# Two-layer transformer trunk: attention mixers and a sixteen-expert mixture feed-forward

A Trainium2 kernel in Tile, and a series of changes to it. Each change is traced through the code, then its result is given.

The kernel runs two layers, each an attention mixer followed by a mixture of 16 experts, on 256 tokens of width 1024 that stay in `xT`. Weights stream by DMA on the SP queue, those of `load` in program order, into tagged buffers; `todo`, `held`, `free`, `spent` and `issue` decide in the code which tag each half of a weight takes. `moe` walks eight pairs of experts: TensorE gathers up to 64 tokens per expert, multiplies and scatters through PSUM banks, while ScalarE and VectorE move the results out. Tokens above that capacity go through a conditional block whose loop calls `spill` for every expert. Semaphores and slots come from the scheduler: a tile takes its slot at its first write, and its release depends on all of its accesses.

## The inputs

The reference program's inputs, by name, type and shape:

~~~text
x: float32 [1, 256, 1024]
c: float32 [1, 1024]
positions: int32 [1, 256]
ada_w: float32 [2, 1024, 6144]
ada_b: float32 [2, 6144]
norm1_g: float32 [2, 1024]
w_in: float32 [2, 1024, 4768]
hg_lb_logits: float32 [2, 512]
hg_norm_g: float32 [2, 512]
q_norm_g: float32 [2, 384]
w_q_up: float32 [2, 384, 768]
kv_norm_g: float32 [2, 256]
w_kv_up: float32 [2, 256, 1024]
w_br_a: float32 [2, 512, 1024]
w_br_b: float32 [2, 512, 1024]
w_out: float32 [2, 1024, 1024]
norm2_g: float32 [2, 1024]
w_router: float32 [1024, 16]
router_bias: float32 [16]
w_gate: float32 [2, 16, 1024, 512]
w_up: float32 [2, 16, 1024, 512]
w_down: float32 [2, 16, 512, 1024]
final_g: float32 [1024]
~~~

## The kernel

This version passes the check below. Parts that the changes do not touch are left out, as marked.

~~~python
from contextlib import ExitStack
import numpy as np
import concourse.bass as bass
import concourse.tile as tile
from concourse import mybir
from concourse._compat import with_exitstack
F32 = mybir.dt.float32
F32R = mybir.dt.float32r
U8 = mybir.dt.uint8
BF16 = mybir.dt.bfloat16
I32 = mybir.dt.int32
AF = mybir.ActivationFunctionType
ALU = mybir.AluOpType
AX = mybir.AxisListType
ENG = mybir.EngineType
P = 128
T = 256
NT = T // P
D = 1024
J = D // P
DEPTH = 2
EPS = 1e-6
HEADS = 4
LEVELS = (1, 2, 4, 8, 16, 32, 64)
MH = 8
NOPE = 64
ROPE = 32
DQK = NOPE + ROPE
MV = 64
QL = 384
KVL = 256
E = 16
NG = 4
CAP = 64
F = 512
FJ = F // P
IN_COLS = 4768
C_Q, C_F, C_V, C_HG, C_CQ, C_KV, C_KR, C_G = 0, 512, 1024, 1536, 2048, 2432, 2688, 2720
N_LAT = QL + KVL + ROPE
NW = 4
SEC = 8192
HALF = SEC // 2
QUART = SEC // 4
QD = D // 4
BIG = 1e30
MAGIC = 12582912.0
INV2PI = 0.15915494309189535
PI2_A, PI2_B, PI2_C = 6.28125, 0.0019350051879882812, 3.019916e-07
PI_F = 3.1415925
_VEC = [("ident", P), ("iota", CAP), ("mb", 1), ("swap", P), ("inv", 1), ("sgn", 1), ("four", 1), ("lt4", 16),
# ... lines 51 to 53 left out
_AT = {}
for _n, _w in _VEC:
    _AT[_n] = (sum(w for m, w in _VEC[:len(_AT)]), _w)
N_VEC = sum(w for _, w in _VEC)
N_MSK = P * (len(LEVELS) + 2)
SECTIONS = ("qf", "vg", "ga", "gb", "br", "out")
def _constants():
# ... lines 61 to 63 left out
    c["iota"] = np.tile(1 + np.arange(CAP), (P, 1))
# ... lines 65 to 72 left out
    c["lt4"] = np.tile((k[None, :] < k[:, None]).reshape(1, 16), (P, 1))
# ... lines 74 to 79 left out
def _rows(w, lead=0):
    *a, r, n = w.shape
    k = r // P
    w = w.reshape(*a, k, P, n)
    return np.moveaxis(w, -2, -3)
def _lay_out(v):
    parts, msk = _constants()
    def cols(a):
        a = a.reshape(-1, P)
        return a.T
# ... lines 90 to 98 left out
    def pick(*spans):
        return np.concatenate([w_in[..., a:b] for a, b in spans], axis=-1)
# ... lines 101 to 114 left out
    we = np.empty((DEPTH, E // 2, 3, P, SEC), np.float32)
    for i, n in enumerate(("w_gate", "w_up", "w_down")):
        w = _rows(v[n])
        w = w.reshape(DEPTH, E // 2, 2, *w.shape[2:])
        w = w.transpose(0, 1, 3, 4, 2, 5)
        if i == 2:
            w = w.reshape(DEPTH, E // 2, P, FJ, 2, 4, 256).transpose(0, 1, 2, 5, 3, 4, 6)
        we[:, :, i] = w.reshape(DEPTH, E // 2, P, SEC)
    xT = np.moveaxis(v["x"][0].reshape(T, J, P), 0, 2).transpose(1, 0, 2)
    d = {"x": xT, "pos": v["positions"], "vec": vec, "msk": msk, "lat": lat, "wb": wb,
         "wq": wq, "wkv": wkv.reshape(DEPTH, P, -1), "ada": ada,
         "adat": adat, "crow": v["c"], "we": we}
    return {k: np.ascontiguousarray(a) for k, a in d.items()}
def _ap(t, dims):
    return bass.AP(tensor=t.tensor, offset=t.offset, ap=[t.ap[0]] + [list(d) for d in dims])
@with_exitstack
def trunk(ctx: ExitStack, tc: tile.TileContext, x, pos, vec_in, msk_in, lat_in, wb, wq_in, wkv_in, ada_in, adat_in, crow_in, we,
          out, stop=None):
    nc = tc.nc
    pe, ve, ac, gp = nc.tensor, nc.vector, nc.scalar, nc.gpsimd
    one = ctx.enter_context(tc.tile_pool(name="one", bufs=1))
    wk = ctx.enter_context(tc.tile_pool(name="wk", bufs=1))
    ps = ctx.enter_context(tc.tile_pool(name="ps", bufs=8, space=bass.MemoryType.PSUM))
    uid = [0]
    def nm(s):
        uid[0] += 1
        return f"{s}_{uid[0]}"
    def bank():
        return ps.tile([P, 512], F32, tag="bank", name=nm("bank"))
    def t2(name, shape=None, dt=F32):
        return wk.tile(shape or [P, 2, T], dt, tag="t2", bufs=6, name=nm(name))
    def solo(tag, shape, dt=F32):
        return wk.tile(shape, dt, tag=tag, bufs=1, name=nm(tag))
    def mm(o, l, r, start, stop):
        pe.matmul(o, l, r, start=start, stop=stop)
    size = {t: HALF for t in ("A0", "A1", "B0", "B1", "C0", "C1", "x0", "x1")}
    size.update(r0=QUART, r1=QUART, hA=QUART, n8=QUART, vm=QUART // 2, attn=QUART // 2)
    free = set(size) - {"vm", "attn", "hA"}
    blocked = {"C0", "C1", "x0", "x1"}
    held = {}
    def load(o, src):
        tc.keep_in_program_order(nc.sync.dma_start(o, src))
    def fetch(key, tag, src, at=0, cuts=1):
        assert tag in free, (key, tag)
        free.discard(tag)
        n = src.shape[-1]
        t = wk.tile([P, size[tag]], F32, tag=tag, bufs=1, name=nm("_".join(map(str, key)) + tag))
        o = t if len(src.shape) == 2 else t.rearrange("p (q n) -> p q n", n=n)
        for c in range(cuts):
            c = slice(c * n // cuts, (c + 1) * n // cuts)
            load(o[..., c], src[..., c])
        held.setdefault(key, []).append((at, t, tag))
    vec = one.tile([P, N_VEC], F32, name="vec")
    nc.sync.dma_start(vec, vec_in)
    def v_(name, i=0, n=None):
        o, w = _AT[name]
        return vec[:, o + i:o + (i + n if n else w)]
    crow = one.tile([P, D], F32, name="crow")
    nc.sync.dma_start(crow, bass.AP(tensor=crow_in.tensor, offset=crow_in.offset, ap=[[0, P], [1, D]]))
    xT = one.tile([P, J, T], F32, name="xT")
    nc.sync.dma_start(xT, x)
    posi = solo("vm", [P, T], I32)
    nc.sync.dma_start(posi, bass.AP(tensor=pos.tensor, offset=pos.offset, ap=[[0, P], [1, T]]))
    msk = one.tile([P, len(LEVELS) + 1, P], U8, name="msk")
    ident, swap = v_("ident"), v_("swap")
    first = {(i, q): wk.tile([P, HALF], F32, tag=t, bufs=1, name=f"first{i}{q}")
             for i, q, t in ((1, 0, "B1"), (0, 0, "B0"), (1, 2, "C0"), (0, 2, "x0"))}
    def first_load(h):
        for q in (h, h + 1):
            for i in (1, 0):
                nc.sync.dma_start(first[i, h][:, (q - h) * QUART:(q - h + 1) * QUART], ada_in[i, q])
    first_load(0)
    ada_at = {0: [(0, 2), (0, 3), (0, 4), (0, 5), (1, 0), (1, 1)], 1: [(1, 2), (1, 3), (1, 4), (1, 5)]}
    todo, atodo, layer = [], [], [-1]
    for l in range(DEPTH):
        todo.append([("sec", l, n, h) for n in ("lat",) + SECTIONS for h in range(2)])
        todo.append([("moe", l, p, i, h) for p in range(E // 2) for i in range(3) for h in range(2)
                     if (p, i, h) not in ((0, 2, 1), (1, 1, 1))])
    def issue():
        while todo and not todo[0]:
            todo.pop(0)
        for n, part in enumerate(todo[:2]):
            while part:
                key = part[0]
                if key[0] == "sec":
                    tags = ("A0", "A1", "B0") if key[2] in ("lat", "qf") else ("A0", "A1")
                elif key[1] > layer[0] or n and todo[0] and (todo[0][0][0] == "moe" or todo[0][0][2] in ("lat", "qf")):
                    break
                else:
                    tags = ("B0", "B1", "C0", "C1", "x0", "x1") + (() if n and todo[0] else ("A0", "A1"))
                s = [t for t in tags if t in free and t not in blocked]
                if not s:
                    break
                part.pop(0)
                if key[0] == "sec":
                    _, l, name, h = key
                    fetch(key, s[0], lat_in[l, h] if name == "lat" else wb[l, SECTIONS.index(name), h],
                          cuts=4 if key == ("sec", 1, "lat", 0) else 1)
                    if key == ("sec", 0, "lat", 0):
                        first_load(2)
                else:
                    _, l, p, i, h = key
                    fetch(key[:4], s[0], we[l, p, i][:, h * HALF:(h + 1) * HALF], h * HALF,
                          cuts=(1 if p < E // 2 - 1 else 4 if (i, h) in ((1, 1), (2, 1)) else 2))
            if part and part[0][0] == "moe":
                break
        while atodo:
            s = [t for t in ("r0", "r1") if t in free]
            if not s:
                break
            key = atodo.pop(0)
            fetch(key, s[0], adat_in[key[1:]])
    def early(l):
        at = HALF
        for t in ("vm", "attn", "r1"):
            free.add(t)
            fetch(("moe", l, 0, 2), t, we[l, 0, 2][:, at:at + size[t]], at)
            at += size[t]
    def late(l):
        free.add("hA")
        for q, t in enumerate(("n8", "hA")):
            at = HALF + q * QUART
            fetch(("moe", l, 1, 1), t, we[l, 1, 1][:, at:at + QUART], at)
    def take(*key):
        return held[key][0][1]
    def done(*key):
        free.update(tag for _, _, tag in held.pop(key))
        issue()
    again, used_up = {}, {}
    def spent(l, p, i, j):
        for e in list(held["moe", l, p, i]):
            at, t, tag = e
            n = t.shape[1]
            if not at <= j * 1024 < at + n:
                continue
            if p == 0 and n == HALF:
                if tag not in again:
                    again[tag] = todo[0].pop(0)
                _, a, b, c, h = again[tag]
                q = slice(j * 1024 - at, (j + 1) * 1024 - at)
                load(t[:, q], we[a, b, c][:, h * HALF:(h + 1) * HALF][:, q])
            used_up[tag] = used_up.get(tag, 0) + 1024
            if used_up[tag] == n:
                del used_up[tag]
                held["moe", l, p, i].remove(e)
                if tag in again:
                    _, a, b, c, h = again.pop(tag)
                    held.setdefault(("moe", a, b, c), []).append((h * HALF, t, tag))
                else:
                    free.add(tag)
        issue()
    def own(*tags):
        for t in tags:
            assert t in free, t
            blocked.add(t)
    def disown(*tags):
        blocked.difference_update(tags)
        issue()
    def section(l, name):
        def cols(k, c):
            w = take("sec", l, name, c // 512).rearrange("p (k n) -> p k n", k=J)
            return w[:, k:k + 4, c % 512:c % 512 + P]
        return cols
    def expert(l, p, i, o):
        at, t, _ = max((x for x in held["moe", l, p, i] if x[0] <= o), key=lambda x: x[0])
        return t, o - at
    one1 = one.tile([P, 1], F32, name="one1")
    gp.memset(one1, 1.0)
    ones = one1.to_broadcast([P, P])
    epsb = one.tile([P, 1], F32, name="epsb")
    gp.memset(epsb, EPS)
    one1b = one.tile([P, 1], BF16, name="one1b")
    gp.memset(one1b, 1.0)
    onesb = one1b.to_broadcast([P, P])
    ca = one.tile([P, J], F32, name="ca")
    ac.activation(ca, v_("c"), AF.Silu)
    ac.activation(crow, crow, AF.Silu)
    mod = [one.tile([P, 6, J], F32, name=f"mod{l}") for l in range(DEPTH)]
    def ada_sum(l, s, q, w, part):
        b = bank()
        for j in range(J):
            g = 32 * (j % 4)
            op = pe.matmul(b[g:g + 32, :QD], ca[:, j:j + 1].to_broadcast([P, 32]), w[:, j * QD:(j + 1) * QD],
                           start=j < 4, stop=j >= 4, tile_position=(0, g))
            if j == 0:
                tc.keep_in_program_order(op)
        ac.copy(part, b[:, :QD])
        return l, s, q, part, v_("four")
    def ada_finish(l, s, q, part, col):
        b = bank()
        for j in range(2):
            mm(b[:, j:j + 1], part[:, j * P:(j + 1) * P], col, True, True)
        ve.tensor_add(mod[l][:, s, 2 * q:2 * q + 2], b[:, :2], v_("adab", (l * 6 + s) * J + 2 * q, 2))
# ... lines 308 to 321 left out
    def warm(col, func=AF.Sqrt):
        w = wk.tile([P, 1], F32, tag="warm", bufs=2, name=nm("warm"))
        ac.activation(w, col, func, bias=epsb, scale=0.0)
    def square_sum(b, q):
        sq = t2("sq")
        ac.activation(sq, xT[:, 2 * q:2 * q + 2, :], AF.Square)
        for i in range(2):
            mm(b[:, :T], ones, sq[:, i, :], q + i == 0, q + i == 4)
    def rstd(b):
        r = t2("rstd", [P, T])
        ac.activation(r, b[:, :T], AF.Sqrt, bias=epsb, scale=1.0 / D)
        ve.reciprocal(r, r)
        return r
    def normed(b):
        r = rstd(b)
        hs = []
        for j in range(0, J, 2):
            hs.append(t2("h"))
            ve.tensor_mul(hs[-1], xT[:, j:j + 2, :], r.unsqueeze(1).to_broadcast([P, 2, T]))
        return hs
    def split(hi, lo, src, eng=ve):
        return ac.copy(hi, src), eng.tensor_tensor(lo, src, hi, ALU.subtract)
    lb = one.tile([P, 2, HEADS], F32, name="lb")
    oml = one.tile([P, 2, HEADS], F32, name="oml")
    tri = one.tile([P, P], BF16, name="tri")
    cosT = one.tile([P, T], F32, name="cosT")
    sinT = one.tile([P, T], F32, name="sinT")
# ... lines 349 to 380 left out
    def masks():
        trif, mskf = t2("trif", [P, P]), solo("vm", [P, len(LEVELS) + 1, P])
        nc.sync.dma_start(trif, msk_in[:, N_MSK - P:])
        nc.sync.dma_start(mskf, msk_in[:, :N_MSK - P].rearrange("p (n t) -> p n t", t=P))
        gp.tensor_copy(tri, trif)
        gp.tensor_copy(msk, mskf)
# ... lines 387 to 391 left out
    def first_mod(h, modulate):
        last = None
        for q in (h, h + 1):
            for i in (1, 0):
                part = wk.tile([P, QD], F32, tag="acc", bufs=2, name=nm("part"))
# ... lines 397 to 405 left out
    def mixer(l, hs, after):
# ... lines 407 to 413 left out
        HG, GQ = (wk.tile([P, HALF], F32, tag=t, bufs=1, name=nm(t)) for t in ("C0", "C1"))
# ... lines 415 to 418 left out
        QK = GQ[:, 2048:4096].rearrange("p (a h t) -> p a h t", a=2, h=HEADS)
# ... lines 420 to 423 left out
        a = wk.tile([P, J], F32, tag="acol", bufs=2, name=nm("acol"))
        n1g = v_("n1g", l * J, J)
        def scale_col(js):
            ve.scalar_tensor_tensor(a[:, js], sc1[:, js], 1.0, n1g[:, js], op0=ALU.add, op1=ALU.mult)
        def scaled(j, r):
            h = t2("h")
            for i in range(2):
                k = j + i
                ve.scalar_tensor_tensor(h[:, i, :], xT[:, k, :], a[:, k:k + 1], r, op0=ALU.mult, op1=ALU.mult)
                ac.activation(hh[:, k, :], h[:, i, :], AF.Identity, bias=sh1[:, k:k + 1])
                ve.scalar_tensor_tensor(hl[:, k, :], h[:, i, :], sh1[:, k:k + 1], hh[:, k, :],
                                        op0=ALU.add, op1=ALU.subtract)
        def modulate(j):
            js, h = slice(j, j + 2), hs[j // 2]
            scale_col(js)
            for i in range(2):
                k = j + i
                ac.activation(hh[:, k, :], h[:, i, :], AF.Identity, bias=sh1[:, k:k + 1], scale=a[:, k:k + 1])
                ve.tensor_scalar(h[:, i, :], h[:, i, :], a[:, k:k + 1], sh1[:, k:k + 1], op0=ALU.mult, op1=ALU.add)
            ve.tensor_tensor(hl[:, js, :], h, hh[:, js, :], ALU.subtract)
        aside = []
        def tick():
            for g in list(aside):
                if next(g, aside) is aside:
                    aside.remove(g)
        W = solo("x1", [P, NW, 2, 4, P], F32R)
        unit = [0]
        def wunit(src, eng=ve):
            u = unit[0] % NW
            unit[0] += 1
            v = [W[:, u, i] for i in range(2)]
            if src.shape[1] < 4:
                v = [a.rearrange("p k n -> p (k n)").rearrange("p (k n) -> p k n", k=2) for a in v]
            if len(src.shape) == 4:
                split(*(a.rearrange("p k (d n) -> p k d n", d=4) for a in v), src)
            else:
                for op in split(*v, src, eng):
                    if eng is gp:
                        tc.keep_in_program_order(op)
            tick()
            return v
        def product(w, x, k0, o, first, last):
            wh, wl = w
            for k in range(4):
                for q, (a, b) in enumerate(((wh, x[0]), (wh, x[1]), (wl, x[0]))):
                    pe.matmul(o, a[:, k, :], b[:, k0 + k, :], start=first and k == 0 and q == 0,
                              stop=last and k == 3 and q == 2)
        def dense(w, c0, x, o, ks=(0, 4), kx=0):
            for n, k in enumerate(ks):
                product(wunit(w(k, c0)), x, k - kx, o, n == 0, n == len(ks) - 1)
        def pair(w, c0, x, **kw):
            b = bank()
            for i in range(2):
                dense(w, c0 + i * P, x, b[:, i * T:(i + 1) * T], **kw)
            return b
        def gemm(lhs, rhs, n, o):
            for k in range(n):
                mm(o, lhs(k), rhs(k), k == 0, k == n - 1)
        hx = (hh, hl)
        k0 = QL + KVL
        cq = HG[:, 3072:3840].rearrange("p (b t) -> p b t", b=3)
        ckv = HG[:, 2048:2560].rearrange("p (b t) -> p b t", b=2)
        lat = [cq[:, 0, :], cq[:, 1, :], cq[:, 2, :], ckv[:, 0, :], ckv[:, 1, :]]
        bs = [bank() for _ in range(6)]
        ready = []
        if l == 0:
            for _ in first_mod(0, modulate):
                pass
            second = first_mod(2, modulate)
        else:
            scale_col(slice(0, J))
            w = take("sec", l, "lat", 0)[:, :4 * N_LAT].rearrange("p (k n) -> p k n", k=4)
            for k in range(4):
                if k == 2:
                    r = rstd(sums[-1])
                ready.append(wunit(w[:, k, :4 * P].rearrange("p (i n) -> p i n", i=4)))
            for j in range(0, J, 2):
                scaled(j, r)
            second = iter(())
        for k in (0, 4):
            w = take("sec", l, "lat", k // 4)[:, :4 * N_LAT].rearrange("p (k n) -> p k n", k=4)
            for j, (wh, wl) in enumerate(ready):
                for i in range(4):
                    for q, (a, b) in enumerate(((wh, hh), (wl, hh), (wh, hl))):
                        pe.matmul(bs[i][:, :T], a[:, i, :], b[:, j, :], start=j == 0 and q == 0, stop=False)
            for i in range(len(ready), 6):
                if i < 5:
                    src = w[:, :, i * P:(i + 1) * P]
                else:
                    src = w[:, :, k0:k0 + ROPE].unsqueeze(2).to_broadcast([P, 4, 4, ROPE])
                product(wunit(src), hx, k, bs[i][:, :T], k == 0, k == 4)
                if k == 0 and i:
                    next(second, None)
            ready = []
            done("sec", l, "lat", k // 4)
            if k == 0:
                atodo.extend(("ada", *a, q) for a in ada_at[l] for q in range(4))
                issue()
        if l == 0:
            masks()
        aside.append(ada_steps(ada_at[l], 6, 2 if l == 0 else 3))
        for i in range(5):
            ac.copy(lat[i], bs[i][:, :T])
        kr = t2("kr")
        ac.copy(kr[:, 0, :], bs[5][:, :T])
        qkT = solo("x0", [P, 2, MH, T])
        qT, kT = qkT[:, 0], qkT[:, 1]
        def kr_rope():
            b = bank()
            mm(b[:, :T], swap, kr[:, 0, :], True, True)
            rows = slice(64, 96)
            ve.tensor_mul(kr[rows, 1, :], kr[rows, 0, :], cosT[rows])
            ve.tensor_mul(kr[rows, 0, :], b[rows, :T], sinT[rows])
            ve.tensor_add(kr[rows, 0, :], kr[rows, 0, :], kr[rows, 1, :])
            ac.copy(kT[rows], kr[rows, 0, :].unsqueeze(1).to_broadcast([32, MH, T]))
# ... lines 539 to 551 left out
        def lat_norm():
            for i in range(2):
                for t in range(NT):
                    ve.reciprocal(r[:, i, t * P:(t + 1) * P], r[:, i, t * P:(t + 1) * P])
                    yield
            for i in range(5):
                gcol = v_("qng", 3 * l + i, 1) if i < 3 else v_("kvng", 2 * l + i - 3, 1)
                ve.scalar_tensor_tensor(lat[i], lat[i], gcol, r[:, i // 3, :], op0=ALU.mult, op1=ALU.mult)
                yield
# ... lines 561 to 582 left out
        def up(wt, xs, dst):
            for i in range(2):
                b = bank()
                for h in range(2):
                    n = 2 * i + h
                    gemm(lambda k: wt[:, k, n * P:(n + 1) * P], lambda k: xs[k], len(xs), b[:, h * T:(h + 1) * T])
                for q in range(2):
                    ac.copy(dst[0:64, 4 * i + q:4 * i + q + 3:2, :],
                            b[64 * q:64 * q + 64, :].rearrange("p (h t) -> p h t", h=2))
# ... lines 592 to 614 left out
        def odd(t, n):
            m = LEVELS[n]
            return t.rearrange("p (b m) -> p b m", m=2 * m)[:, :, m:]
        def diagonal():
            for t in range(NT):
                b = bank()
                for h in range(HEADS):
                    mm(b[:, h * P:(h + 1) * P], QK[:, 1, h, t * P:(t + 1) * P], qs[:, h, t * P:(t + 1) * P],
                       True, True)
                ve.copy_predicated(attn[:, t], msk[:, 0, :].unsqueeze(1).to_broadcast([P, HEADS, P]),
                                   b.rearrange("p (h t) -> p h t", h=HEADS))
        def level_products(n):
            m = LEVELS[n]
            b = bank()
            for t in range(NT):
                for h in range(HEADS):
                    o = b[:, (t * HEADS + h) * 64:(t * HEADS + h + 1) * 64]
                    mm(o.rearrange("p (b m) -> p b m", m=m), QK[:, 1, h, t * P:(t + 1) * P],
                       odd(QK[:, 0, h, t * P:(t + 1) * P], n), True, True)
            nb = 64 // m
            mk = odd(msk[:, n + 1, :], n).unsqueeze(1).to_broadcast([P, NT * HEADS, nb, m])
            ve.copy_predicated(odd(attn.rearrange("p t h k -> p (t h k)"), n).rearrange("p (x b) m -> p x b m", b=nb),
                               mk, b.rearrange("p (x b m) -> p x b m", b=nb, m=m))
        def level_update(n):
            m = LEVELS[n]
            nb = HEADS * T // (2 * m)
            v = _ap(QK[:, 0], [[HEADS * T - m, 2], [2 * m, nb], [1, m]])
            v = bass.AP(tensor=v.tensor, offset=v.offset + m, ap=v.ap)
            f = _ap(tot[n], [[1, 2], [2, nb], [0, m]])
            ve.tensor_mul(v, v, f)
            if n < 6:
                ve.tensor_mul(tot[n + 1], tot[n][:, 0::2], tot[n][:, 1::2])
        ob = solo("o9", [P, 2, 4, T], F32R)
        scale = DQK ** -0.5
        def scores(t, hs):
# ... lines 650 to 656 left out
            mx = wk.tile([P, 4], F32, tag="mx", bufs=2, name=nm("mx"))
            sm = wk.tile([P, 4], F32, tag="sm", bufs=2, name=nm("sm"))
# ... lines 659 to 689 left out
        def gate(w, g, i):
            b = pair(w, 256 * i, hx)
            ac.activation(g[:, 2 * i:2 * i + 2, :], b, AF.Tanh, scale=0.5)
# ... lines 693 to 813 left out
        hg1 = wk.tile([P, J], F32, tag="hg1", bufs=1, name=nm("hg1"))
# ... lines 815 to 818 left out
        for i in range(4):
            b = pair(w, 256 * i, mg)
            for h in range(2):
                j = 2 * i + h
                ve.scalar_tensor_tensor(xT[:, j, :], b[:, h * T:(h + 1) * T], hg1[:, j:j + 1],
                                        xT[:, j, :], op0=ALU.mult, op1=ALU.add)
            if i % 2:
                done("sec", l, "out", i // 2)
            if i in (1, 2):
                next(after)
        disown("x1")
        late(l)
    def moe(l):
        sh2, sc2, g2 = (mod[l][:, s, :] for s in (3, 4, 5))
        acol = wk.tile([P, J], F32, tag="acol", bufs=2, name=nm("acol"))
        ve.scalar_tensor_tensor(acol, sc2, 1.0, v_("n2g", l * J, J), op0=ALU.add, op1=ALU.mult)
        small = wk.tile([P, 512], F32, tag="acc", bufs=2, name=nm("small"))
        used = [0]
        def sm(shape, name, dt=F32):
            if dt != F32:
                return wk.tile(shape, dt, tag=name, bufs=1, name=nm(name))
            n = int(np.prod(shape[1:]))
            v = small[:, used[0]:used[0] + n]
            used[0] += n
            return v.rearrange("p (a b) -> p a b", b=shape[2]) if len(shape) == 3 else v
        wr = v_("wr").rearrange("p (j e) -> p j e", j=J)
        wrs = t2("wrs", [P, 2, J, E])
        for q, c in enumerate((acol, sh2)):
            ve.tensor_tensor(wrs[:, q], wr, c.unsqueeze(2).to_broadcast([P, J, E]), ALU.mult)
        yield
        b = bank()
        for j in range(J):
            mm(b[:, :E], ones, wrs[:, 1, j, :], j == 0, j == J - 1)
        lsh = sm([P, E], "lsh")
        ve.tensor_copy(lsh, b[:, :E])
        yield
        ssq = sm([P, NT, 3], "ssq")
        rt = sm([P, NT], "rt")
        bx, lo = {}, []
        for i in range(2):
            for t in range(NT):
                if i == 0:
                    lo.append(bank())
                bx[t, i] = bank()
            for h in range(2):
                for t in range(NT):
                    b = bx[t, i]
                    ts = slice(t * P, (t + 1) * P)
                    for q in (2 * h, 2 * h + 1):
                        j = 4 * i + q
                        pe.transpose(b[:, q * P:(q + 1) * P], xT[:, j, ts], ident)
                        mm(lo[t][:, :E], xT[:, j, ts], wrs[:, 0, j, :], j == 0, j == J - 1)
                    if i or h:
                        q = slice(h * T if i else 0, (h + 1) * T)
                        ac.activation(t2("sq", [P, 512])[:, q], b[:, q], AF.Square, accum_out=ssq[:, t, i + i * h:i + i * h + 1])
            if i == 0:
                yield
        ve.tensor_reduce(rt, ssq, axis=AX.X, op=ALU.add)
        ac.activation(rt, rt, AF.Sqrt, bias=epsb, scale=1.0 / D)
        warm(rt[:, 0:1], AF.Sigmoid)
        rv = sm([P, NT], "rv")
        ve.reciprocal(rv, rt)
        TE = [P, NT, E]
        TG = [P, NT, NG]
        sc = sm(TE, "sc")
        for t in range(NT):
            ve.scalar_tensor_tensor(sc[:, t, :], lo[t][:, :E], rv[:, t:t + 1], lsh, op0=ALU.mult, op1=ALU.add)
        ac.activation(sc, sc, AF.Sigmoid)
        hth, htl = solo("hB", [P, NT, J, P], F32R), solo("r0", [P, NT, J, P], F32R)
        for (t, i), b in bx.items():
            ac.activation(hth[:, t, 4 * i:4 * i + 4, :], b.rearrange("p (q d) -> p q d", q=4), AF.Copy, scale=rv[:, t:t + 1])
        bi = sm(TE, "bi")
        ve.tensor_add(bi, sc, v_("rb").unsqueeze(1).to_broadcast(TE))
        b4 = bi.rearrange("p t (g i) -> p (t g) i", i=4)
        lt4 = v_("lt4").rearrange("p (i j) -> p i j", i=4)
        cmp = t2("cmp", [P, 8 * NT * E])
        def ahead(v, n, o):
            sh = [P, n, 4, 4]
            vi, vj = v.unsqueeze(3).to_broadcast(sh), v.unsqueeze(2).to_broadcast(sh)
            c = cmp[:, :32 * n].rearrange("p (n i j) -> p n i j", n=n, i=4)
            gt, eq = c[..., 0:4], c[..., 4:8]
            ve.tensor_tensor(eq, vj, vi, ALU.is_equal)
            ve.tensor_tensor(eq, eq, lt4.unsqueeze(1).to_broadcast(sh), ALU.mult)
            ve.tensor_tensor(gt, vj, vi, ALU.is_gt)
            ve.tensor_reduce(o, c, axis=AX.X, op=ALU.add)
        ec, gc, gs = sm(TE, "ec"), sm(TG, "gc"), sm(TG, "gs")
        e4 = ec.rearrange("p t (g i) -> p (t g) i", i=4)
        ahead(b4, NT * NG, e4)
        top = sm([P, NT * NG, 4], "top")
        ve.scalar_tensor_tensor(top, e4, 2.0, b4, op0=ALU.is_lt, op1=ALU.mult)
        ve.tensor_reduce(gs.rearrange("p t g -> p (t g)"), top, axis=AX.X, op=ALU.add)
        ahead(gs, NT, gc)
        selb = sm(TE, "selb", BF16)
# ... lines 912 to 923 left out
        ve.scalar_tensor_tensor(rq, rank, 1.0, selb, op0=ALU.add, op1=ALU.mult)
        def one_hot(p):
            oh = t2("oh", [P, NT, 4, CAP], F32R)
            sh = [P, 4, CAP]
            for t in range(NT):
                ve.tensor_tensor(oh[:, t], v_("iota").unsqueeze(1).to_broadcast(sh),
                                 rq[:, t, 2 * p:2 * p + 4].unsqueeze(2).to_broadcast(sh), ALU.is_equal)
            return oh.rearrange("p t a s -> p t (a s)")
# ... lines 932 to 946 left out
        sr = wk.tile([P, 512], F32R, tag="acc", bufs=2, name=nm("sr"))
# ... lines 948 to 952 left out
        wcol = sm([P, E // 2], "wcol")
        def build_scatter(p, oh):
            b = bank()
            for q in range(2):
                for t in range(NT):
                    mm(b[:, q * T + t * P:q * T + (t + 1) * P], oh[:, t, q * P:(q + 1) * P], identr, True, True)
            ac.copy(St[p // 4][:, p % 4:p % 4 + 2, :], b.rearrange("p (q t) -> p q t", q=2))
        def weights(p, oh):
            b = bank()
            for q in range(2):
                for n in range(4):
                    e = 2 * (p + q)
                    mm(b[:, 2 * q:2 * q + 2], oh[:, n // 2, q * P:(q + 1) * P], cws[:, n % 2, n // 2, e:e + 2],
                       n == 0, n == 3)
            for q in range(2):
                h = slice(64 * q, 64 * q + 64)
                ve.tensor_copy(wcol[h, p:p + 2], b[h, q:q + 3:2])
        def gather(oh, chunks=range(4), ahead=1):
            for c in range(0, len(chunks), ahead):
                bs = [(i, bank()) for i in chunks[c:c + ahead]]
                for x in (hth, htl):
                    for i, b in bs:
                        for q in range(2):
                            for n in range(2):
                                mm(b[:, q * T:(q + 1) * T], x[:, n, 2 * i + q, :], oh[:, n], x is hth and q == n == 0,
                                   x is htl and q == n == 1)
                for i, b in bs:
                    for q in range(2):
                        j, bq = 2 * i + q, b[:, q * T:(q + 1) * T]
                        o = xe[:, j].rearrange("p a s -> p (a s)")
                        if q:
                            ac.activation(o, bq, AF.Identity, bias=sh2[:, j:j + 1], scale=acol[:, j:j + 1])
                        else:
                            ve.tensor_scalar(o, bq, acol[:, j:j + 1], sh2[:, j:j + 1], op0=ALU.mult, op1=ALU.add)
        def pair_mm(x, i, p, middle=None):
            b = bank()
            for j in range(J):
                if middle:
                    middle(j)
                for q in range(2):
                    w, o = expert(l, p, i, (2 * j + q) * 512)
                    pe.matmul(b[64 * q:64 * q + 64, :], x(j, q), w[:, o:o + 512],
                              start=(j == 0), stop=(j == J - 1), tile_position=(0, 64 * q))
                spent(l, p, i, j)
            return b
        def down(x, p, b, c, n):
            for j in range(FJ):
                for q in range(2):
                    w, o = expert(l, p, 2, c * 2048 + (2 * j + q) * 256)
                    pe.matmul(b[64 * q:64 * q + 64].rearrange("p (c n) -> p c n", n=256)[:, c % 2:c % 2 + n],
                              x[:, j, 64 * q:64 * q + 64], _ap(w[:, o:o + 256], [[2048, n], [1, 256]]),
                              start=(j == 0), stop=(j == FJ - 1), tile_position=(0, 64 * q))
                for k in range(c, c + n) if j % 2 else ():
                    spent(l, p, 2, 2 * k + j // 2)
        def scatter(p, chunks=range(4)):
            for i in chunks:
                b = bank()
                for q in range(2):
                    j = 2 * i + q
                    for n in range(2):
                        mm(b[:, q * T:(q + 1) * T], yv[:, n, j * P:(j + 1) * P], St[p // 4][:, p % 4, :],
                           n == 0, n == 1)
                for q in range(2):
                    j = 2 * i + q
                    ve.scalar_tensor_tensor(xT[:, j, :], b[:, q * T:(q + 1) * T], g2[:, j:j + 1],
                                            xT[:, j, :], op0=ALU.mult, op1=ALU.add)
        def overflow():
            over = nc.values_load(cmaxi[0:1, 0:1], engines=[ENG.SP, ENG.Activation, ENG.DVE, ENG.PE, ENG.Pool],
                                  min_val=0, max_val=T)
            with tc.If(over > CAP):
                hT = solo("hA", [P, J, T])
                for t in range(NT):
                    for i in range(2):
                        b = bank()
                        for q in range(4):
                            for n, x in enumerate((hth, htl)):
                                mm(b[:, q * P:(q + 1) * P], x[:, t, 4 * i + q, :], identr, n == 0, n == 1)
                        for q in range(4):
                            j = 4 * i + q
                            ve.tensor_scalar(hT[:, j, t * P:(t + 1) * P], b[:, q * P:(q + 1) * P],
                                             acol[:, j:j + 1], sh2[:, j:j + 1], op0=ALU.mult, op1=ALU.add)
                with tc.For_i(0, E // 2, 1) as p:
                    for q in range(2):
                        spill(l, p, q, hT, left[:, :, q::2], g2)
        def rest(j):
            if j in (2, 4):
                gather(oh, (j // 2 + 1,))
        gather(oh, (0, 1), 2)
        for p in range(E // 2):
            xs = lambda j, q: xe[:, j, p % 2, 64 * q:64 * q + 64]
            bg = pair_mm(xs, 0, p, None if p else rest)
            if p == E // 2 - 1:
                overflow()
            he = t2("he", [P, FJ, P])
            sg = t2("sg", [P, FJ, P])
            ac.activation(sg, bg.rearrange("s (j f) -> s j f", j=FJ), AF.Silu)
            last = p == E // 2 - 1
            if last:
                scatter(p - 1)
            nxt = p + 1 if p % 2 and not last else None
            if nxt:
                oh = one_hot(nxt)
            bu = pair_mm(xs, 1, p)
            ve.tensor_tensor(he, bu.rearrange("s (j f) -> s j f", j=FJ), sg, ALU.mult)
            if p == 0:
                weights(0, oh)
            if nxt:
                gather(oh)
                weights(nxt, oh)
                build_scatter(nxt, oh)
            elif p and not last:
                scatter(p - 1, (0, 1))
            b = bank()
            for j in range(FJ):
                pe.transpose(b[:, j * P:(j + 1) * P], he[:, j, :], ident)
            heT = t2("heT", [P, FJ, P])
            ac.copy(heT, b.rearrange("p (j s) -> p j s", j=FJ))
            if p and not last:
                scatter(p - 1, range(4) if nxt else (2, 3))
            wc = wcol[:, p:p + 1]
            def take_out(b, c, n):
                d = slice(c * 256, (c + n) * 256)
                s = slice(c % 2 * 256, (c % 2 + n) * 256)
                ac.activation(yv[:, 0, d], b[:, s], AF.Copy, scale=wc)
                ve.scalar_tensor_tensor(yv[:, 1, d], b[:, s], wc, yv[:, 0, d], op0=ALU.mult, op1=ALU.subtract)
            if last:
                warm(heT[:, 0, 0:1])
            else:
                b0, b1 = bank(), bank()
                down(heT, p, b0, 0, 2)
            if p == 0:
                down(heT, p, b1, 2, 1)
                down(heT, p, b1, 3, 1)
                St = [solo(n, [P, 4, T], F32R) for n in ("vm", "attn")]
                yv = solo("r1", [P, 2, D], F32R)
                build_scatter(0, one_hot(0))
                take_out(b0, 0, 2)
                take_out(b1, 2, 2)
            elif not last:
                take_out(b0, 0, 2)
                down(heT, p, b1, 2, 2)
                take_out(b1, 2, 2)
            else:
                for c in range(4):
                    b = bank()
                    down(heT, p, b, c, 1)
                    take_out(b, c, 1)
                    if c:
                        scatter(p, (c - 1,))
        scatter(p, (3,))
        sums.append(bank())
        for i in range(4):
            square_sum(sums[-1], i)
    def spill(l, p, q, hT, lefts, g2):
        gu, wd = solo("n8", [P, 2, J, P]), solo("vm", [P, D])
        w, u = solo("row", [P, 2 * T]), solo("hid", [P, T + NT])
        ldiag = w[:, 0:T].rearrange("p (t d) -> p t d", t=NT)
        lrow, hh = w[:, T:2 * T], u[:, 0:T]
        lcol = u[:, T:T + NT].unsqueeze(2)
        ve.tensor_copy(lcol, lefts[:, :, bass.ds(p, 1)])
        for t in range(NT):
            ve.tensor_scalar(ldiag[:, t, :], ident, lcol[:, t, :], None, op0=ALU.mult)
        b = bank()
        for t in range(NT):
            mm(b[:, t * P:(t + 1) * P], ones, ldiag[:, t, :], True, True)
        ve.tensor_copy(lrow, b[:, :T])
        for fb in range(FJ):
            for i in range(2):
                nc.sync.dma_start(gu[:, i], we[l, bass.ds(p, 1), i].rearrange(
                    "o p (j q f) -> p (o j) q f", j=J, q=2)[:, :, q, fb * P:(fb + 1) * P])
            nc.sync.dma_start(wd.rearrange("p (h n) -> p h n", h=4), we[l, bass.ds(p, 1), 2].rearrange(
                "o p (h j n) -> p (o h) j n", h=4, j=J)[:, :, 2 * fb + q, :])
            b = bank()
            for i in range(2):
                for j in range(J):
                    mm(b[:, i * T:(i + 1) * T], gu[:, i, j, :], hT[:, j, :], j == 0, j == J - 1)
            ac.activation(hh, b[:, :T], AF.Silu)
            ve.tensor_mul(hh, hh, b[:, T:])
            ve.tensor_mul(hh, hh, lrow)
            for j in range(0, J, 2):
                b = bank()
                for i in range(2):
                    mm(b[:, i * T:(i + 1) * T], wd[:, (j + i) * P:(j + i + 1) * P], hh, True, True)
                for i in range(2):
                    ve.scalar_tensor_tensor(xT[:, j + i, :], b[:, i * T:(i + 1) * T], g2[:, j + i:j + i + 1],
                                            xT[:, j + i, :], op0=ALU.mult, op1=ALU.add)
    def final():
        o, xg = (solo(t, [P, J, T]) for t in ("hA", "hB"))
        for j in range(J):
            if j < 4:
                gp.tensor_scalar(xg[:, j, :], xT[:, j, :], v_("fg", j, 1), None, op0=ALU.mult)
            else:
                ac.activation(xg[:, j, :], xT[:, j, :], AF.Copy, scale=v_("fg", j, 1))
        r = rstd(sums[-1])
        for j, eng in zip((4, 0, 2, 6), (gp, ve, ve, ve)):
# ... lines 1148 to 1167 left out
def kernel(**inputs):
# ... lines 1169 to 1172 left out
    for name, a in _lay_out(inputs).items():
        arrays[f"in_{name}"] = a
        args.append(nc.dram_tensor(f"in_{name}", a.shape, mybir.dt.from_np(a.dtype), kind="ExternalInput").ap())
    out = nc.dram_tensor("out_x", (P, J, T), F32, kind="ExternalOutput").ap()
# ... lines 1177 to 1182 left out
~~~

## The check

Each version is built for the chip and then run in the instruction-level simulator with its race detector on. The run must end, and the outputs must be finite and agree with the reference within bounds. A version can fail by a data race (a PSUM bank conflict among them), a semaphore race, a deadlock, NaN or inf, wrong values, a read of memory that it has not written, or a refusal by the build. The simulator fills memory that was never written with NaN and refuses most reads of bytes that still belong to an earlier tile. Tile gives a tile its slot at its first write; tiles of one tag take their slots in the order in which the code first writes them, while other ready work may be reordered; a deadlock over slots is found when the kernel is built.

## Change 1, to the kernel above

~~~diff
--- before.py
+++ after.py
@@ -189,7 +189,7 @@
     for l in range(DEPTH):
         todo.append([("sec", l, n, h) for n in ("lat",) + SECTIONS for h in range(2)])
         todo.append([("moe", l, p, i, h) for p in range(E // 2) for i in range(3) for h in range(2)
-                     if (p, i, h) not in ((0, 2, 1), (1, 1, 1))])
+                     if (p, i, h) != (0, 2, 1)])
     def issue():
         while todo and not todo[0]:
             todo.pop(0)
~~~

The change adds the second half of the `w_up` weights of pair 1 to `todo`, while `late` still fetches the same half into `n8` and `hA`. Two things are to be checked: whether `expert` and `spent` read and retire each of the overlapping entries in `held` correctly, and whether the lengthened `todo` order gives every later load a tag without a circular wait over slots.

`late` appends `n8` at 4096 and `hA` at 6144 to `held["moe", l, 1, 1]`; the new key adds a third entry at 4096, 4096 columns wide. `expert` takes the greatest start not above `o`, so columns from 6144 come from `hA`, and on the tie at 4096 `max` keeps the entry that stands first. Both tied tiles hold the same columns of `we[l, 1, 1]`, so either is right. `spent` visits every entry that covers `j * 1024`: `n8` counts 2048 at j = 4 and 5, `hA` at j = 6 and 7, the third 4096 at j = 4 to 7. Counts are per tag, so each entry is removed once and its tag freed.

`todo` now has 47 moe keys per layer, still in the order in which `pair_mm` and `down` use them. A reload in `spent` rewrites a chunk of the same tile after the matmuls that read it and needs no slot. Any other load from `todo` takes a tag from `free`. No read that an ordered load waits for depends on that load or on one behind it, so no circle closes.

Verdict: it passes the check.

Result: the version passed the check.

## Change 2, to the kernel above

~~~diff
--- before.py
+++ after.py
@@ -1031,9 +1031,10 @@
                             j = 4 * i + q
                             ve.tensor_scalar(hT[:, j, t * P:(t + 1) * P], b[:, q * P:(q + 1) * P],
                                              acol[:, j:j + 1], sh2[:, j:j + 1], op0=ALU.mult, op1=ALU.add)
+                room = solo("r0", [P, 2, J, P]), solo("hB", [P, QUART])
                 with tc.For_i(0, E // 2, 1) as p:
                     for q in range(2):
-                        spill(l, p, q, hT, left[:, :, q::2], g2)
+                        spill(l, p, q, hT, left[:, :, q::2], g2, room)
         def rest(j):
             if j in (2, 4):
                 gather(oh, (j // 2 + 1,))
@@ -1103,12 +1104,12 @@
         sums.append(bank())
         for i in range(4):
             square_sum(sums[-1], i)
-    def spill(l, p, q, hT, lefts, g2):
-        gu, wd = solo("n8", [P, 2, J, P]), solo("vm", [P, D])
-        w, u = solo("row", [P, 2 * T]), solo("hid", [P, T + NT])
-        ldiag = w[:, 0:T].rearrange("p (t d) -> p t d", t=NT)
-        lrow, hh = w[:, T:2 * T], u[:, 0:T]
-        lcol = u[:, T:T + NT].unsqueeze(2)
+    def spill(l, p, q, hT, lefts, g2, room):
+        gu, w = room
+        wd = w[:, 0:1024]
+        ldiag = w[:, 1024:1280].rearrange("p (t d) -> p t d", t=NT)
+        lrow, hh = w[:, 1280:1536], w[:, 1536:1792]
+        lcol = w[:, 1792:1792 + NT].unsqueeze(2)
         ve.tensor_copy(lcol, lefts[:, :, bass.ds(p, 1)])
         for t in range(NT):
             ve.tensor_scalar(ldiag[:, t, :], ident, lcol[:, t, :], None, op0=ALU.mult)
~~~

The change makes `spill` use two tiles under the tags `r0` and `hB`, created once before the `For_i` loop, in place of `n8`, `vm`, `row` and `hid`. Two things are to be checked: whether the `room` tiles get their slots only after the last reads of `htl` and `hth`, and whether one pair of tiles is correctly ordered across both `spill` calls and all loop iterations.

`hth` holds tag `hB` and `htl` holds `r0`, each with bufs=1. `gather` reads them last at p = 5, but `overflow` reads both again at p = 7 inside `tc.If(over > CAP)`, in `enumerate((hth, htl))`. `hth` was written outside the block, and its release depends on all its accessors, so on the whole `If`, which is scheduled as one unit.

`room` is named before `tc.For_i`, yet its `hB` tile takes a slot at its first write, `ve.tensor_copy(lcol, ...)` inside the loop. The loop therefore needs `hB`: one slot, one held by `hth`, none free. `hth` lets go when the `If` ends, the `If` ends after its loop, and the loop waits for `hB`. That closes the circle. `r0` has the same fault through `htl`, met second because `gu` is written after `lcol`.

One pair of tiles over both `spill` calls is ordered: accesses to the same tiles are tracked, and the loop's back edge is a full barrier. The build stops earlier, in a deadlock over `hB`.

Verdict: it deadlocks.

Result: the version deadlocked.

~~~text
DeadlockException: Deadlock detected!
Tile hB_408_3719 (needed by I-3720, BassTileLoopBlock from kernel.py::1035) is waiting for a slot of tag 'hB' of pool 'wk' (bufs=1); all of that tag's slots are held by hB_246_2579.
If the tiles on a line above must be live at the same time, raise bufs= for their tag or give some of them another tag.
  line 1178, in kernel: with tile.TileContext(nc) as tc:
~~~

## Change 3, to the kernel above

~~~diff
--- before.py
+++ after.py
@@ -259,7 +259,8 @@
                 held["moe", l, p, i].remove(e)
                 if tag in again:
                     _, a, b, c, h = again.pop(tag)
-                    held.setdefault(("moe", a, b, c), []).append((h * HALF, t, tag))
+                    o = QUART if (b, c, h) == (1, 1, 1) else 0
+                    held.setdefault(("moe", a, b, c), []).append((h * HALF + o, t[:, o:], tag))
                 else:
                     free.add(tag)
         issue()
@@ -496,7 +497,7 @@
             for k in range(4):
                 if k == 2:
                     r = rstd(sums[-1])
-                ready.append(wunit(w[:, k, :4 * P].rearrange("p (i n) -> p i n", i=4)))
+                ready.append(wunit(w[:, k, :4 * P].rearrange("p (i n) -> p i n", i=4), gp))
             for j in range(0, J, 2):
                 scaled(j, r)
             second = iter(())
~~~

The change lets a reloaded tile enter `held` as a slice at an offset, and moves the subtraction for the layer-1 `ready` units to GpSimd. Two things are to be checked: whether the program order put on those copies and subtractions leaves no circular wait with the first write of `W` in `x1`, and whether `t[:, o:]` matches the data loaded for every key in `again`.

The four `ready` units take u = 0 to 3 of `NW = 4`, so their splits write disjoint parts of the one tile `W`. Its slot in `x1` was held before by tiles of layer 0, whose readers precede `rstd(sums[-1])`'s input, the sum that `moe` forms after its last `scatter`. Each copy waits for that slot and for the loaded `lat` section; each subtraction waits for its own `hi`. `aside` is still empty, so `tick()` inserts nothing. All these waits point backward in the code, and program order points the same way, so no circle closes. `src`, `hi` and `lo` lie in SBUF; the Trainium skill's "GPSIMD Engine Reference" denies GpSimd access to PSUM, not to SBUF.

`again` holds only keys popped from `todo[0]`, and `todo` leaves out (1, 1, 1). The test `(b, c, h) == (1, 1, 1)` is therefore never true and `o` is 0 for every key. The entry starts at `h * HALF`, `t[:, 0:]` keeps 4096 columns, and four loads of 1024 have filled them all.

Verdict: it passes the check.

Result: the version passed the check.

## Change 4, to the kernel above

~~~diff
--- before.py
+++ after.py
@@ -852,28 +852,24 @@
         lsh = sm([P, E], "lsh")
         ve.tensor_copy(lsh, b[:, :E])
         yield
-        ssq = sm([P, NT, 3], "ssq")
+        ssq = sm([P, NT, 2], "ssq")
         rt = sm([P, NT], "rt")
         bx, lo = {}, []
         for i in range(2):
             for t in range(NT):
                 if i == 0:
                     lo.append(bank())
-                bx[t, i] = bank()
-            for h in range(2):
-                for t in range(NT):
-                    b = bx[t, i]
-                    ts = slice(t * P, (t + 1) * P)
-                    for q in (2 * h, 2 * h + 1):
-                        j = 4 * i + q
-                        pe.transpose(b[:, q * P:(q + 1) * P], xT[:, j, ts], ident)
-                        mm(lo[t][:, :E], xT[:, j, ts], wrs[:, 0, j, :], j == 0, j == J - 1)
-                    if i or h:
-                        q = slice(h * T if i else 0, (h + 1) * T)
-                        ac.activation(t2("sq", [P, 512])[:, q], b[:, q], AF.Square, accum_out=ssq[:, t, i + i * h:i + i * h + 1])
+                b = bx[t, i] = bank()
+                ts = slice(t * P, (t + 1) * P)
+                for q in range(4):
+                    j = 4 * i + q
+                    pe.transpose(b[:, q * P:(q + 1) * P], xT[:, j, ts], ident)
+                    mm(lo[t][:, :E], xT[:, j, ts], wrs[:, 0, j, :], j == 0, j == J - 1)
+                sq = t2("sq", [P, 512])
+                ac.activation(sq, b, AF.Square, accum_out=ssq[:, t, i:i + 1])
             if i == 0:
                 yield
-        ve.tensor_reduce(rt, ssq, axis=AX.X, op=ALU.add)
+        ve.tensor_add(rt, ssq[:, :, 0], ssq[:, :, 1])
         ac.activation(rt, rt, AF.Sqrt, bias=epsb, scale=1.0 / D)
         warm(rt[:, 0:1], AF.Sigmoid)
         rv = sm([P, NT], "rv")
~~~

The change runs the transposes one token block at a time, squares each full bank in one activation, and adds two columns of `ssq` instead of reducing three. Two things are to be checked: whether the two columns of `ssq` together cover all eight chunks of `xT` before `rt` is formed, and whether the new first-write order of `sq` and bank tiles lets every `t2` and `bank` slot be released.

For each t and i, `b` receives four transposes, j = 4i to 4i + 3, and one `AF.Square` then reads all 512 columns into `ssq[:, t, i:i + 1]`. Column 0 sums chunks 0 to 3 and column 1 sums chunks 4 to 7, which is 8 × 128 = 1024 = `D` values per token. `ve.tensor_add` reads both columns for both t, so the tracked dependencies put `rt` after all four activations.

Banks are first written in the order `b`, `lo[0]`, `b`, `lo[1]`, `b`, `b`: six of eight, the same order as before the change. The `lo` banks are read into `sc` and the others through `bx.items()`, whose `htl` reads come behind one further bank, `rk`, the seventh of eight, while `pair` in `mixer` takes one at a time. Each `lo[t]` sum stays open over eight j in a bank of its own; by the Trainium skill's "PSUM — Partial Sum Buffer", a start flag clears bits only in the bank it writes. Of the six `t2` slots, `wrs` takes one and the four `sq` tiles four; no `sq` has a reader, so each is released after its own write.

Verdict: it passes the check.

Result: the version passed the check.

## Change 5, on top of change 1

~~~diff
--- before.py
+++ after.py
@@ -148,7 +148,7 @@
     def mm(o, l, r, start, stop):
         pe.matmul(o, l, r, start=start, stop=stop)
     size = {t: HALF for t in ("A0", "A1", "B0", "B1", "C0", "C1", "x0", "x1")}
-    size.update(r0=QUART, r1=QUART, hA=QUART, n8=QUART, vm=QUART // 2, attn=QUART // 2)
+    size.update(r0=QUART, r1=QUART, hA=QUART, vm=QUART // 2, attn=QUART // 2)
     free = set(size) - {"vm", "attn", "hA"}
     blocked = {"C0", "C1", "x0", "x1"}
     held = {}
@@ -232,9 +232,7 @@
             at += size[t]
     def late(l):
         free.add("hA")
-        for q, t in enumerate(("n8", "hA")):
-            at = HALF + q * QUART
-            fetch(("moe", l, 1, 1), t, we[l, 1, 1][:, at:at + QUART], at)
+        fetch(("moe", l, 1, 1), "hA", we[l, 1, 1][:, HALF:HALF + QUART], HALF)
     def take(*key):
         return held[key][0][1]
     def done(*key):
@@ -252,14 +250,16 @@
                     again[tag] = todo[0].pop(0)
                 _, a, b, c, h = again[tag]
                 q = slice(j * 1024 - at, (j + 1) * 1024 - at)
-                load(t[:, q], we[a, b, c][:, h * HALF:(h + 1) * HALF][:, q])
+                if q.start >= QUART or (b, c, h) != (1, 1, 1):
+                    load(t[:, q], we[a, b, c][:, h * HALF:(h + 1) * HALF][:, q])
             used_up[tag] = used_up.get(tag, 0) + 1024
             if used_up[tag] == n:
                 del used_up[tag]
                 held["moe", l, p, i].remove(e)
                 if tag in again:
                     _, a, b, c, h = again.pop(tag)
-                    held.setdefault(("moe", a, b, c), []).append((h * HALF, t, tag))
+                    o = QUART if (b, c, h) == (1, 1, 1) else 0
+                    held.setdefault(("moe", a, b, c), []).append((h * HALF + o, t[:, o:], tag))
                 else:
                     free.add(tag)
         issue()
~~~

The change stops `late` from loading weights into `n8`, so `late` fetches one quarter into `hA` and `spent` reloads only the upper quarter of that half into a reused tile. Two things are to be checked: whether `hA` and the sliced tile together give `expert` loaded data at every offset, and whether `used_up` counts the sliced tile so that its tag is freed after its last read.

`size` has eight tags of `HALF`, and (1, 1, 1) is the ninth moe key. Pair 0 puts none of those tags in `free`, because `p == 0 and n == HALF` reloads its tiles in place, so `spent` pops this key into `again`. Chunks at 0 and 1024 are skipped; those at 2048 and 3072 pass `q.start >= QUART` and are loaded. The entry becomes `(HALF + QUART, t[:, QUART:], tag)`. `expert` then finds (1, 1, 0) for columns 0 to 4095, `hA` for 4096 to 6143 and the slice for 6144 to 8191, with offsets 0 to 2047 in the last two. The stale lower half of `t` is never addressed.

`del used_up[tag]` cleared the count when pair 0 finished with the tile, and `again.pop(tag)` removed the key. In pair 1, `n = t.shape[1]` is 2048 for the slice, and only j = 6 and 7 cover it. They add 2 × 1024, which equals `n` after the matmuls of j = 7, so `free.add(tag)` follows the last read. `hA` is freed likewise after j = 5.

Verdict: it passes the check.

Result: the version passed the check.

## Change 6, to the kernel above

~~~diff
--- before.py
+++ after.py
@@ -1056,12 +1056,11 @@
             ve.tensor_tensor(he, bu.rearrange("s (j f) -> s j f", j=FJ), sg, ALU.mult)
             if p == 0:
                 weights(0, oh)
-            if nxt:
+            if p % 2 and p + 1 < E // 2:
+                oh = one_hot(p + 1)
                 gather(oh)
-                weights(nxt, oh)
-                build_scatter(nxt, oh)
-            elif p and not last:
-                scatter(p - 1, (0, 1))
+                weights(p + 1, oh)
+                build_scatter(p + 1, oh)
             b = bank()
             for j in range(FJ):
                 pe.transpose(b[:, j * P:(j + 1) * P], he[:, j, :], ident)
~~~

The change calls `one_hot(p + 1)` just before `gather` while the earlier `one_hot(nxt)` call remains, and removes the branch that calls `scatter(p - 1, (0, 1))`. Two things are to be checked: whether the `scatter` calls cover all four chunks of every pair exactly once, and whether the two `oh` tiles of one iteration fit the `t2` slots with `he`, `sg` and `heT`.

`nxt` is set only for p = 1, 3 and 5. There the remaining call `scatter(p - 1, range(4) if nxt else (2, 3))` covers all four chunks of pairs 0, 2 and 4. Pair 6 is scattered in full under `if last`, and pair 7 chunk by chunk at the end. For p = 2, 4 and 6 `nxt` is `None`, so the call passes `(2, 3)`, and the branch that did chunks 0 and 1 is gone.

Chunk i updates j = 2i and 2i + 1 of `xT`. Pairs 1, 3 and 5 therefore never scatter their result to j = 0 to 3, which is features 0 to 511, in either layer. Six of sixteen experts lose half of what they should scatter, and layer 1 reads the damaged `xT` from layer 0, so features from 512 up change as well.

The `t2` slots hold. At p = 1, 3 and 5 the first writes are `sg`, the first `oh`, `he`, the second `oh` and `heT`, five of six slots, and the first `oh` has no reader. Nothing blocks; the run ends with wrong values.

Verdict: it gives wrong values.

Result: the version gave wrong values.

~~~text
output 0 (1, 256, 1024): relative error 3.964e-01 (under 2e-2 is asked for); farthest at (0, 223, 788): 35.07280349731445 for -3.3347158432006836
~~~
